# A change to a kernel

A Trainium2 kernel in raw Bass. Each change is traced through the code before it is run; then its result is given, and at the end why.

## The inputs

From the reference program:

~~~python
D_MODEL = 1024
BATCH = 1
SEQ = 256
DEPTH = 2
HEAD_DIM = 64
ROPE_DIM = HEAD_DIM // 4
ROPE_THETA = 500000.0
NORM_EPS = 1e-6
NEG_INF = -1e30
FORCE_SCORE = 1e6
MOBA_HEADS = D_MODEL // (2 * HEAD_DIM)
MOBA_BLOCK = 256
MOBA_TOPK = 3
MOBA_QCHUNK = 32
DIFF_HEADS = D_MODEL // (4 * HEAD_DIM)
DIFF_VDIM = 2 * HEAD_DIM
DIFF_QCHUNK = 128
MOBA_W = MOBA_HEADS * HEAD_DIM
DIFF_QK_W = DIFF_HEADS * 2 * HEAD_DIM
DIFF_V_W = DIFF_HEADS * DIFF_VDIM
EVEN_IN = 3 * MOBA_W + 2 * DIFF_QK_W + DIFF_V_W
EVEN_MIX = MOBA_W + DIFF_V_W
NSA_HEADS = D_MODEL // HEAD_DIM
NSA_GROUP = 4
NSA_KV_HEADS = NSA_HEADS // NSA_GROUP
CMP_BLOCK = 32
CMP_STRIDE = 16
CMP_HIDDEN = 256
SLC_BLOCK = 64
SLC_TOPN = 16
WINDOW = 512
NSA_QCHUNK = 16
NSA_Q_W = NSA_HEADS * HEAD_DIM
NSA_KV_W = NSA_KV_HEADS * HEAD_DIM
ODD_IN = NSA_Q_W + 6 * NSA_KV_W + 3 * NSA_HEADS
ODD_MIX = NSA_Q_W
MOE_GROUPS = 4
MOE_PER_GROUP = 4
MOE_EXPERTS = MOE_GROUPS * MOE_PER_GROUP
MOE_TOPK = 2
MOE_FF = 256
DEPTH_2 = 1
def setup_inputs(seed=0):
    out = dict(first_inputs(seed))
    for name, value in second_inputs(seed + 1).items():
        if name != "x":
            out[name + "_2"] = value
    return out
def setup_inputs(seed=0):
    import zlib
    import numpy as np
    out = dict(_drawn_inputs(seed))
    spreads = {}
    factors = {'norm1_g': 8.0,
     'norm2_g': 3.541,
     'ev_lambda': 8.0,
     'ev_subln_g': 6.379,
     'od_cmp_pos': 5.244,
     'od_cmp_b1': 8.0,
     'od_cmp_b2': 27.39,
     'moe_bg': 6.619,
     'moe_be': 8.0,
     'b_mod_2': 3.979,
     'conv_b_2': 5.006,
     'd_skip_2': 5.72,
     'ssd_norm_w_2': 6.205,
     'forget_b_2': 25.776,
     'b_router_group_2': 18.442,
     'b_router_expert_2': 56.318,
     'ln2_b_2': 2.822}
    for name, (base, spread) in spreads.items():
        noise = np.random.default_rng([zlib.crc32(name.encode()), seed]).standard_normal(out[name].shape)
        drawn = base * np.exp(spread * noise) if base else spread * noise
        out[name] = jnp.asarray(drawn.astype(out[name].dtype))
    for name, factor in factors.items():
        out[name] = (out[name] * factor).astype(out[name].dtype)
    return out
~~~

## The kernel

This version passes the check below. Parts that the changes do not touch are left out, as marked.

~~~python
import math
from contextlib import ExitStack
import numpy as np
import concourse.bass as bass
from concourse import mybir
F32 = mybir.dt.float32
F32R = mybir.dt.float32r
ALU = mybir.AluOpType
ACT = mybir.ActivationFunctionType
AX = mybir.AxisListType
P = 128
T = 256
TT = T // P
D = 1024
C = D // P
HD = 64
HALF_ROPE = 8
SCALE = HD ** -0.5
NEG = -1e30
RMS_EPS = 1e-6
LN_EPS = 1e-5
ALPHA = 2 ** 0.25
LAMBDA_INIT = 0.8 - 0.6 * math.exp(0.0)
NSLOT = 6
SLOT = 4096
# ... lines 26 to 33 stand in the diff
_n = 0
for _name, _k in PHASES:
    TILE[_name] = _n
    _n += _k
NTILES = _n
def tile_of(name, j):
    return TILE["wo_last"] if name == "wo" and j else TILE[name] + j
def mod_tile_of(G, k):
    return MOD_TILE[G] + k
LOADS_PER_TILE = {}
for _n in range(NTILES):
    LOADS_PER_TILE[_n] = 1
for _moe in ("moe0", "moe1"):
    for _n in range(TILE[_moe], TILE[_moe] + 16):
        LOADS_PER_TILE[_n] = 2
for _n in range(TILE["cmp"], TILE["cmp"] + 2):
    LOADS_PER_TILE[_n] = 1
def slot_of(n):
    return (n + 1) % NSLOT
LANDED = {}
_count = [0] * NSLOT
# ... lines 55 to 64 stand in the diff
                ("h2", 4), ("qkv1", 12), ("cmph", 1), ("att1", 48), ("h3", 4),
                ("h4", 4), ("xs", 4), ("btok", 1), ("gated", 4), ("qk2", 4), ("att2", 8),
                ("merged", 4), ("h5", 4)]
_n = 0
for _name, _k in TRANS_STAGES:
    TRANS[_name] = _n
    _n += _k
TRANS_END = {_name: TRANS[_name] + _k for _name, _k in TRANS_STAGES}
PROJ_STAGES = [("evin", 6, 1, 1), ("evout", 2, 0, 1), ("odin", 6, 1, 1), ("odout", 2, 0, 1),
               ("xbc", 4, 1, 1), ("z", 2, 1, 0), ("ssdo", 2, 1, 1),
               ("atto", 2, 0, 1), ("wo", 2, 0, 1)]
PROJ = {}
PROJ_ACT, PROJ_DVE = [], []
for _name, _k, _a, _d in PROJ_STAGES:
    PROJ[_name] = len(PROJ_ACT)
    for _ in range(_k):
        PROJ_ACT.append((PROJ_ACT[-1] if PROJ_ACT else 0) + _a)
        PROJ_DVE.append((PROJ_DVE[-1] if PROJ_DVE else 0) + _d)
QKV_STEP = [1 + (C * _u + C - 1) // 6 for _u in range(6)]
SOFT = {"att0": 0, "att1": 8, "att2": 24}
OTB = {"att0": 0, "att1": 8, "att2": 16}
ACT_ONCE = {_name: _n + 1 for _n, _name in enumerate(
    ["cact_ready", "lam_exp", "kcmp_out", "cscore_exp", "dt_exp", "dt_ln", "alog_exp"])}
NORMS = ["h0", "h1", "h2", "h3", "h4", "h5"]
# ... lines 89 to 106 left out
class Semaphores(dict):
# ... lines 108 to 116 left out
def emit(nc, ctx, p, rope_dram, out):
# ... lines 118 to 211 left out
    THIN = {"h1": 0, "h3": 1, "h4": 2, "h5": 3}
    FOUR_BANKS = {"h0": None, "h2": 4, "h4": 7, "gated": 8}
    def trans_bank(k):
        for name in FOUR_BANKS:
            if TRANS[name] <= k < TRANS_END[name]:
                return B[4 + k - TRANS[name]]
        return B[4 + k % 2]
    def trans_evacuated(eng, k):
        eng.wait_ge(s["tr_act"] if k % 2 == 0 else s["tr_dve"], k // 2 + 1)
    def stage_transposed(eng, name):
        for k in (TRANS_END[name] - 2, TRANS_END[name] - 1):
            if k >= 0:
                trans_evacuated(eng, k)
    def proj_evacuated(eng, m):
        if PROJ_ACT[m]:
            eng.wait_ge(s["proj_act"], PROJ_ACT[m])
        if PROJ_DVE[m]:
            eng.wait_ge(s["proj_dve"], PROJ_DVE[m])
# ... lines 230 to 239 stand in the diff
        at = BETWEEN[name]
        return at.get((j - 1, 1), ()) + at.get((j, 0), ())
    def mod_chunk_steps(name, t):
        if MOD_WORK[name] is None:
            return []
        g, steps = MOD_WORK[name]
        for n in steps:
            if t < n:
                units = range(4 * C * t // n, 4 * C * (t + 1) // n)
                return [(g, k, [a - C * k for a in units if a // C == k]) for k in range(4)
                        if any(a // C == k for a in units)]
            g, t = g + 1, t - n
        return []
    def mod_group_step(name, t, lag):
        if MOD_WORK[name] is None:
            return None
        g, steps = MOD_WORK[name]
# ... lines 257 to 265 left out
    def attention_items(stage_name):
# ... lines 267 to 276 left out
        if stage_name in ("att0", "att2"):
            v0 = 1024 if stage_name == "att0" else QKV_COL[2]
            for c in range(4):
                items.append(dict(
                    soft=u, tr=[k, k + 1], kind="plain", q=c, k=4 + c, gate=None, ot=o + c, ot_first=True,
                    pv=pair_pv(pb, [v0 + (2 * c + i) * HD for i in range(2)], o + c, True, True),
                    forget=2 * c if stage_name == "att2" else None, evac=(OT[:, c, :], B[(o + c) % 2][:, 0:T])))
                u, k = u + 1, k + 2
        if stage_name == "att0":
            for h in range(4):
# ... lines 287 to 293 left out
                items.append(dict(
# ... lines 295 to 297 left out
        if stage_name == "att1":
            for c in range(8):
                g, ot = c // 2, o + c
                for b, (kc0, voff) in enumerate(((16, 3072), (20, 3328))):
                    items.append(dict(
# ... lines 303 to 309 left out
                items.append(dict(
                    soft=None, tr=[k, k + 1], kind="cmp", h=2 * c, pv=pv, ot=ot, ot_first=False, gate=None, forget=None,
                    evac=(OT[:, c, :], B[ot % 2][:, 0:T])))
                k += 2
        return items
    ITEMS = {name: attention_items(name) for name in SOFT}
    ALL = [it for name in ("att0", "att1", "att2") for it in ITEMS[name]]
    READER = {it["soft"]: it["tr"][-1] for it in ALL if it["soft"] is not None}
    LAG = {"att0": 2, "att1": 2, "att2": 1}
    BUFFERS = {"att0": 3, "att1": 3, "att2": 2}
    SCORE_OF, SCORE_BEFORE = {}, {}
    _user = {}
    for _name in ("att0", "att1", "att2"):
        for it in ITEMS[_name]:
            if it["soft"] is not None:
                SCORE_OF[it["soft"]] = (it["soft"] - SOFT[_name]) % BUFFERS[_name]
                SCORE_BEFORE[it["soft"]] = _user.get(SCORE_OF[it["soft"]])
                _user[SCORE_OF[it["soft"]]] = it["soft"]
    PREV_PV = {}
    last_on = {}
    for n, it in enumerate(ALL):
        it["pvn"] = n
# ... lines 332 to 339 stand in the diff
                      wide_out_act=16, wide_out_dve=16, wide_summed=4, wide_added=4, slot_summed=1, slot_w_ready=1,
                      comb_parts=1, x_rounded=2, x_low_made=2)
    def past(name, i):
        return WIDE_COUNT[name] * i
    GATHERS = [(0, 0), (0, 1), (0, 2), (0, 3), (0, 4), (1, 0), (0, 5), (1, 1), (0, 6), (1, 2), (0, 7), (1, 3),
               (1, 4), (1, 5), (1, 6), (1, 7)]
    GATHERED = {it: n + 1 for n, it in enumerate(GATHERS)}
    H_NAME = {it: "wide_h_dve" if it[1] % 2 else "wide_h_act" for it in GATHERS}
    H_OUT = {it: n + 1 for par in range(2) for n, it in enumerate([g for g in GATHERS if g[1] % 2 == par])}
    GATHER_BANK = {it: (7 if it[1] % 2 else 4) if it[0] else 5 + it[1] % 2 for it in GATHERS}
    Pm_flat = Pm[:].rearrange("p a b -> p (a b)")
    PT_flat = PT[:].rearrange("p a b -> p (a b)")
    tmp_flat = tmp[:].rearrange("p a b -> p (a b)")
    dts_flat = dts[:].rearrange("p a b c -> p (a b c)")
    mask_rows, w2c_flat = mask384[:], w2c[:].rearrange("p a b c -> p (a b c)")
    NR, NO = 4, 2
    wide_h = [A_flat[:, 512 * c:512 * (c + 1)] for c in range(C)]
    x_low = A_parts_flat[:, 4 * D:6 * D].rearrange("p (a d) -> p a d", a=TT)
# ... lines 358 to 370 left out
    wT_small = [pb_parts[:, r // 4, 2 * D + T * (r % 4):2 * D + T * (r % 4 + 1)] for r in range(2 * NR)]
# ... lines 372 to 379 left out
    out_low_small = [A_parts_flat[:, 512 * r:512 * (r + 1)] for r in range(NR)]
# ... lines 381 to 388 left out
    wT = [pb_parts[:, r // 4, 2 * D + T * (r % 4 + 1):2 * D + T * (r % 4 + 2)] for r in range(2 * NR)]
# ... lines 390 to 394 left out
    out_high = [OT_parts_flat[:, 512 * r:512 * (r + 1)] for r in range(NR)] + [A_parts_flat[:, 3 * D:3 * D + 512]]
    out_low = [pb_parts[:, b // 2, 512 * (b % 2):512 * (b % 2 + 1)] for b in range(NR)] + [
# ... lines 397 to 420 left out
    def evacuate_p(eng, it, k, copy, done):
# ... lines 422 to 424 left out
        rows, width = (NCMP, T) if it["kind"] == "cmp" else (P, 384)
        copy(PT[0:rows, k % 2, 0:width], B[4 + k % 2][0:rows, 0:width]).then_inc(s[done], 1)
    def routing_exp(act, name):
        i = MOE[name]["idx"]
        act.wait_ge(s["route_shifted"], i + 1)
        nc.scalar.activation(rt[:, :, 0:2, :], rt[:, :, 0:2, :], ACT.Exp).then_inc(s["route_exp"], 1)
    def overflows(eng, name):
        i = MOE[name]["idx"]
# ... lines 433 to 436 left out
    def _(sp):
# ... lines 438 to 440 left out
        def load(n, slot, view, src, wait=True):
# ... lines 442 to 446 left out
        def columns(w, n0, col0, tiles):
            for j in range(tiles):
                n = n0 + j
                load(n, slot_of(n), kview(slot_of(n)),
                     w.rearrange("(c p) n -> p c n", p=P)[:, :, col0 + 512 * j:col0 + 512 * (j + 1)])
# ... lines 452 to 487 left out
        def moe_rest(name, wg, wu, wd):
            i, n_end = MOE[name]["idx"], TILE[name] + (48 if name == "moe2" else 24)
            F = wg.shape[-1]
            nk = F // P
            gv = wg.rearrange("e (c p) f -> e p c f", p=P)
            uv = wu.rearrange("e (c p) f -> e p c f", p=P)
            dv = wd.rearrange("e (k p) d -> e p k d", p=P)
            over = overflows(sp, name)
            with sp.If(over > 0):
                sp.wait_ge(tile_used, n_end)
                with sp.Fori(0, 16) as e:
                    sp.wait_ge(s[f"rest_used{i}"], e + 1)
                    for slot, v, n in ((0, gv, C), (1, uv, C), (2, dv, nk)):
                        dst = ring[slot][:, 0:n * v.shape[-1]].rearrange("p (c f) -> p c f", c=n)
                        sp.dma_start(dst, v[bass.ds(e, 1)].rearrange("o p c f -> (o p) c f")).then_inc(
                            s[f"rest_landed{i}"], 16)
                sp.wait_ge(s[f"rest_used{i}"], 17)
        columns(p["ada_w"][0], TILE["mod_a"], 0, 2)
        sp.dma_start(x[:], p["x"].rearrange("b (a q) d -> q (b a) d", q=P)).then_inc(s["x_loaded"], 16)
# ... lines 507 to 514 stand in the diff
        for j in range(2):
# ... lines 516 to 523 stand in the diff
        columns(p["w_in_2"][0], TILE["z"], 0, 2)
        columns(p["w_in_2"][0], TILE["qkv"], 3088, 3)
        columns(p["w_mod_2"][0], TILE["mod_gated"], 2048, 4)
        columns(p["w_ssd_o_2"][0], TILE["ssdo"], 0, 2)
        columns(p["w_in_2"][0], TILE["gates"], 4632, 4)
        n = TILE["atto"]
        load(n, slot_of(n), kview(slot_of(n), D), p["w_att_o_2"][0].rearrange("(c p) n -> p c n", p=P))
        columns(p["w_o_2"][0], TILE["wo"], 0, 1)
        columns(p["w_mod_2"][0], TILE["mod_merged"], 4096, 2)
        columns(p["w_o_2"][0], TILE["wo_last"], 512, 1)
        columns(p["w_mod_2"][0], TILE["mod_last"], 4096 + 1024, 2)
        moe_slices(p["w_gate_2"][0], p["w_up_2"][0], p["w_down_2"][0])
        moe_rest("moe2", p["w_gate_2"][0], p["w_up_2"][0], p["w_down_2"][0])
        for tt in range(TT):
            sp.wait_ge(s["result"], tt + 1)
            sp.dma_start(out.rearrange("b (a p) d -> p (b a) d", p=P)[:, tt, :], x[:, tt, :]).then_inc(s["stored"], 16)
        sp.wait_ge(s["stored"], 32)
    @block.gpsimd
    def _(pool):
# ... lines 543 to 612 left out
        for c0, j in ((0, 0), (512, 1), (1536, 3), (2048, 4)):
            rope(c0, PROJ["evin"] + j)
# ... lines 615 to 618 left out
        for c0, j in ((0, 0), (512, 1), (1024, 2), (2048, 3), (2560, 4)):
            rope(c0, PROJ["odin"] + j)
# ... lines 621 to 656 left out
    def _(act):
# ... lines 658 to 673 left out
        def small_group(j):
# ... lines 675 to 679 left out
            elif j == 2:
# ... lines 681 to 684 left out
            elif j == 3:
# ... lines 686 to 691 left out
            elif j == 4:
# ... lines 693 to 708 left out
        def thin_copied(hname):
            act.wait_ge(s["thin_made"], THIN[hname] + 1)
            a.copy(thin, B[2][:, 0:T]).then_inc(s["thin_out"], 1)
        def mod_out(G):
            n = MOD_TILES[G]
            tile_ready(act, mod_tile_of(G, n - 1))
            a.copy(mod_raw(G)[:, 0:P * n], B[MOD_RAW_BANK[G]][:, 0:P * n]).then_inc(s["mod_raw_out"], 1)
        def gate_rows(g):
# ... lines 717 to 720 left out
            elif g >= 2:
                act.wait_ge(s["proj_dve"], PROJ_DVE[PROJ["evout" if g == 2 else "odout"] + 1])
            a.copy(gate[:, 0:512], B[6][:])
            a.copy(gate[:, 512:1024], B[7][:]).then_inc(s["gate_rows"], 1)
        def modulated(layer, kind):
            shift, scale = 6 * layer + kind, 6 * layer + kind + 1
            def op(j, bank):
                if j < 2:
                    act.wait_ge(s["mod_ready"], 3 * layer + (3 if kind else 1))
# ... lines 730 to 746 left out
        def attention(name):
            items, lag = ITEMS[name], LAG[name]
            for t in range(len(items) + lag + 2):
# ... lines 750 to 753 left out
                G = mod_group_step(name, t, 0)
                if G is not None:
                    mod_out(G)
# ... lines 757 to 771 left out
                if name == "att2" and t < 4:
# ... lines 773 to 780 left out
        def rounded_pairs(name, tt, high):
            act.wait_ge(s["xn_ready"], MOE[name]["before"] + tt + 1)
            a.copy(pair_chunks(high[:, tt, :]), by_pairs(pb[:, tt, 0:D])).then_inc(s["x_rounded"], 1)
        def pairs_copied(name):
            act.wait_ge(s["pairs_made"], MOE[name]["idx"] + 1)
            a.copy(mod_pairs, B[4][:, 0:16]).then_inc(s["pairs_out"], 1)
        def small_act(name):
            i, n0 = MOE[name]["idx"], TILE[name]
# ... lines 789 to 793 left out
            def silu(half):
                for b in range(NR):
# ... lines 796 to 810 left out
            for b in range(NR):
# ... lines 812 to 816 left out
            for q in range(4):
                for b in range(NR):
                    if b == NR - 1:
                        tile_ready(act, n0 + 2 * C + 2 * q + 1)
                    else:
                        act.wait_ge(s["wide_down"], past("wide_down", i) + (NR - 1) * q + b + 1)
                    a.copy(out_high[b], B[b][:]).then_inc(s["wide_out_act"], 1)
            moe_rest_act(name)
        def moe_rest_act(name):
            i = MOE[name]["idx"]
# ... lines 827 to 837 left out
        def wide_act():
# ... lines 839 to 889 left out
            for q in range(4):
                for b in range(NR + 1):
                    if b < NR:
# ... lines 893 to 897 left out
        mod_out(0)
        trans_out("h0", modulated(0, 0))
        def to_A(j, bank):
            return a.copy(A[:, 2 * j:2 * j + 2, :], bank[:])
        for j in range(6):
            trans_out("qk0", to_A, groups=groups_in("evin", j))
            proj_out("evin", j, to_pb)
            small_group(j)
        trans_out("qk0", to_A, groups=(6, 7))
        act.wait_ge(s["lam_sums"], 1)
        a.activation(lam[:, 2:4], lam[:, 0:2], ACT.Exp).then_inc(s["act_once"], 1)
        attention("att0")
        gate_rows(0)
        trans_out("ob", lambda j, bank: a.activation(OT[:, 4 + 2 * j:6 + 2 * j, :], bank[:], ACT.Copy, scale=subc[:, 0:1]))
        trans_out("h1", modulated(0, 3), [0])
        gate_rows(1)
        tile_ready(act, tile_of("evout", 1))
        rounded_pairs("moe0", 0, x_high_small)
        trans_out("h1", modulated(0, 3), [1])
# ... lines 917 to 923 stand in the diff
        for kv in range(2):
            act.dma_start(b1c[CMP_ROWS[kv], :], p["od_cmp_b1"][0, kv].partition_broadcast(60)).then_inc(s["b1_loaded"], 16)
        trans_out("h2", modulated(1, 0))
        def odd_out(j, b0, b1):
            if j < 2:
                return a.copy(pb[:, 0, 512 * j:512 * (j + 1)], b0[:])
            return odd_kv(a.copy, j, 0, b0)
        for j in range(5):
            trans_out("qkv1", to_A, groups=groups_in("odin", j))
            proj_out("odin", j, odd_out)
        act.wait_ge(s["tail_ready"], 1)
        m = PROJ["odin"] + 5
        a.activation(gts[:, 0, :], B[2 * (m % 2)][:, 0:48], ACT.Sigmoid)
        a.activation(gts[:, 1, :], B[2 * (m % 2) + 1][:, 0:48], ACT.Sigmoid).then_inc(s["proj_act"], 1)
        for kv in range(2):
            act.wait_ge(s["hidden_biased"], kv + 1)
            a.activation(cmph[CMP_ROWS[kv], :], cmph[CMP_ROWS[kv], :], GELU).then_inc(s["hidden_done"], 1)
        trans_out("qkv1", to_A, groups=(8, 9, 10, 11))
        trans_out("cmph", lambda j, bank: a.copy(hidT_c, bank[:, 0:248]))
        act.wait_ge(s["kcmp_ready"], 1)
        a.activation(kcmpT[:], B[6][:, 0:60], ACT.Identity, bias=b2k[:, 0:1]).then_inc(s["act_once"], 1)
        act.wait_ge(s["cscore_shifted"], 1)
        a.activation(pc, pc, ACT.Exp).then_inc(s["act_once"], 1)
        attention("att1")
        gate_rows(2)
        trans_out("h3", modulated(1, 3), [0])
        gate_rows(3)
        act.wait_ge(s["proj_dve"], PROJ_DVE[PROJ["odout"] + 1])
        act.dma_start(rowp[:, 0, :], p["final_g"].partition_broadcast(P)).then_inc(s["rows_param"], 16)
        tile_ready(act, tile_of("odout", 1))
        rounded_pairs("moe1", 0, x_high_small)
        trans_out("h3", modulated(1, 3), [1])
# ... lines 956 to 962 stand in the diff
        thin_copied("h4")
        act.wait_ge(s["dt_abs"], 1)
        a.activation(dts[:, 1], dts[:, 1], ACT.Exp).then_inc(s["act_once"], 1)
        act.wait_ge(s["act_once"], ACT_ONCE["dt_exp"])
        a.activation(dts[:, 2], dts[:, 1], ACT.Ln, bias=1.0).then_inc(s["act_once"], 1)
        a.activation(cs[:, 3, 0:16], alog[:], ACT.Exp).then_inc(s["act_once"], 1)
        act.wait_ge(s["xT_padded"], 1)
        for j in range(4):
            proj_out("xbc", j, lambda j, b0, b1: a.copy(
                xT[:, 4 * j:4 * j + 2, 3:259], b0[:].rearrange("p (c t) -> p c t", t=T)))
            for cc in range(4 * j, 4 * j + 4):
                act.wait_ge(s["conv_done"], cc + 1)
                a.activation(xT[:, cc, 3:259], tmp[:, cc % 2, 0:T], ACT.Silu).then_inc(s["conv_act"], 1)
        act.wait_ge(s["cs_ready"], 1)
        a.activation(cs[:, 1, :], B[7][:, 32:64], ACT.Exp)
        a.activation(cs[:, 2, :], B[7][:, 0:32], ACT.Exp)
        a.copy(cs[:, 0, :], B[7][:, 0:32]).then_inc(s["cs_out"], 1)
# ... lines 980 to 1011 left out
        mod_out(7)
# ... lines 1013 to 1019 left out
        attention("att2")
# ... lines 1021 to 1023 left out
        mod_out(8)
# ... lines 1025 to 1031 left out
        mod_out(9)
# ... lines 1033 to 1035 left out
    def _(dve):
# ... lines 1037 to 1090 left out
        def mod_columns(G):
            dve.wait_ge(s["mod_turned"], G + 1)
            if G >= 8:
                kind = 8 + G
                step(v.tensor_tensor(modc[:, kind, :],
                                     B[MOD_TURN_BANK[G]][:, 0:2 * P].rearrange("p (b r) -> p b r", r=32)[:, :, 0],
                                     col("b_mod_2", 8 * (kind - 12), C), ALU.add))
                step(v.tensor_scalar(modc[:, kind, :], modc[:, kind, :], 1.0, None, ALU.add))
                v.memset(mark[:, 1:2], 0.0).then_inc(s["mod_ready"], 1)
                return
            layer, third = G // 3, G % 3
            dst = modc[:, 2 * G:2 * G + 2, :].rearrange("p a b -> p (a b)")
            bias = col("ada_b", 48 * layer + 16 * third, 16) if layer < 2 else col("b_mod_2", 16 * third, 16)
            step(v.tensor_tensor(dst, B[MOD_TURN_BANK[G]][:].rearrange("p (b r) -> p b r", r=32)[:, :, 0], bias, ALU.add))
            if layer < 2:
                if third != 1:
                    kind = 2 * G + (1 if third == 0 else 0)
                    gain = col("norm1_g" if third == 0 else "norm2_g", 8 * layer, C)
                    step(v.scalar_tensor_tensor(modc[:, kind, :], modc[:, kind, :], 1.0, gain, ALU.add, ALU.mult))
            else:
                part = {0: slice(2 * G + 1, 2 * G + 2), 1: slice(2 * G, 2 * G + 1), 2: slice(2 * G, 2 * G + 2)}[third]
                step(v.tensor_scalar(modc[:, part, :], modc[:, part, :], 1.0, None, ALU.add))
            v.memset(mark[:, 1:2], 0.0).then_inc(s["mod_ready"], 1)
        def attention(name, after_first=None):
            items, lag = ITEMS[name], LAG[name]
            for t in range(len(items) + lag + 2):
# ... lines 1117 to 1161 left out
                G = mod_group_step(name, t, 2)
                if G is not None:
                    mod_columns(G)
        def residual(name, gate, j, tt, alpha=None):
            layer = ("evout", "odout", "wo").index(name)
# ... lines 1167 to 1186 left out
        def residual_norm(name, gate, hname, op):
# ... lines 1188 to 1195 left out
            trans_out(hname, op, [0])
            norm_end(xn, x, 1, False, power).then_inc(s["xn_ready"], 1)
            trans_out(hname, op, [1])
# ... lines 1199 to 1204 left out
        def routing(name):
            i = MOE[name]["idx"]
# ... lines 1207 to 1235 left out
            n = MOE[name]["slots"]
# ... lines 1237 to 1248 left out
        def route_weights(name):
            i = MOE[name]["idx"]
# ... lines 1251 to 1265 left out
        def small_experts(name, gate):
            i, n0 = MOE[name]["idx"], TILE[name]
# ... lines 1268 to 1279 left out
            def hidden(half):
                for b in range(NR):
                    dve.wait_ge(s["wide_silu"], past("wide_silu", i) + NR * half + b + 1)
                    v.scalar_tensor_tensor(rows_small[b], rows_small[b], slot_w[:, NR * half + b:NR * half + b + 1],
                                           B[b][:, 256:512], ALU.mult, ALU.mult).then_inc(s["wide_hid"], 1)
            def turned(half):
                dve.wait_ge(s["wide_turned"], past("wide_turned", i) + 2 * half + 2)
                v.tensor_copy(hidT_small[half][1], B[7][:]).then_inc(s["wide_hid_dve"], 1)
            def low(q):
                for b in range(NR):
                    dve.wait_ge(s["wide_out_act"], past("wide_out_act", i) + NR * q + b + 1)
                    v.tensor_tensor(out_low_small[b], B[b][:], out_high[b].bitcast(F32),
                                    ALU.subtract).then_inc(s["wide_out_dve"], 1)
            def added(j):
                cols_j = slice(512 * j, 512 * (j + 1))
                for tt in range(TT):
                    dve.wait_ge(s["wide_summed"], past("wide_summed", i) + 2 * j + tt + 1)
                    step(v.tensor_tensor(tmp[:, tt, :], B[5 - j + tt][:], gate[:, cols_j], ALU.mult))
                    xs = x[:, tt, cols_j]
# ... lines 1299 to 1305 stand in the diff
                        route_weights(name)
                        comb_split()
                    if it == (0, 7):
                        slot_columns()
                    if it == (1, C - 1):
                        hidden(0)
                    gathered(*it)
            turned(0)
            hidden(1)
            turned(1)
            low(0)
            low(1)
            dve.wait_ge(s["gate_rows"], 2 * i + 2)
            added(0)
            low(2)
            over = overflows(dve, name)
            low(3)
            added(1)
            moe_rest_dve(name, gate, over)
            v.memset(mark[:, 3:4], 0.0).then_inc(s["moe_added"], 1)
        def moe_rest_dve(name, gate, over):
            i, n = MOE[name]["idx"], MOE[name]["slots"]
# ... lines 1328 to 1366 left out
        more = dict(count=dts_flat[:, 0:16], over=dts_flat[:, 16:32],
# ... lines 1368 to 1431 left out
        def wide_experts(gate):
# ... lines 1433 to 1440 left out
            mod_columns(9)
# ... lines 1442 to 1466 left out
            def hidden(half):
                for b in range(4):
                    dve.wait_ge(s["wide_silu"], past("wide_silu", 2) + 5 * half + b + 1)
                    dve.wait_ge(s["wide_inputs"], past("wide_inputs", 2) + 8 * half + 4 + b + 1)
                    v.scalar_tensor_tensor(rows_h[b], rows_h[b], slot_w[:, NR * half + b:NR * half + b + 1], B[b][:],
# ... lines 1472 to 1508 left out
            for q in range(4):
# ... lines 1510 to 1512 left out
                for b in range(NR + 1):
# ... lines 1514 to 1527 left out
        for t, (tile, n, col0, bank) in enumerate(COL_TILES):
# ... lines 1529 to 1535 left out
        mod_columns(0)
# ... lines 1537 to 1542 left out
        for j in range(6):
            trans_out("qk0", to_A, groups=groups_in("evin", j))
            proj_out("evin", j, to_pb)
# ... lines 1546 to 1549 left out
        attention("att0")
# ... lines 1551 to 1564 left out
        residual_norm("evout", gate1, "h1", modulated(0, 3))
        routing("moe0")
        small_experts("moe0", gate2)
# ... lines 1568 to 1583 left out
        for j in range(5):
            trans_out("qkv1", to_A, groups=groups_in("odin", j))
# ... lines 1586 to 1591 left out
            proj_out("odin", j, odd_out)
        v.memset(mark[:, 1:2], 0.0).then_inc(s["proj_dve"], 1)
        dve.wait_ge(s["b1_loaded"], 32)
        tile_ready(dve, TILE["cmp"] + 1)
# ... lines 1596 to 1623 left out
        attention("att1", compressed_softmax)
        residual_norm("odout", gate1, "h3", modulated(1, 3))
        routing("moe1")
        small_experts("moe1", gate2)
# ... lines 1628 to 1725 left out
        mod_columns(7)
# ... lines 1727 to 1737 left out
        attention("att2")
# ... lines 1739 to 1773 left out
        mod_columns(8)
# ... lines 1775 to 1794 left out
    def _(pe):
# ... lines 1796 to 1809 left out
        def token_transposes(name, src, ready, before, col0=0, tiles=range(TT)):
            for tt in tiles:
                pe.wait_ge(s[ready], before + tt + 1)
                if tt and FOUR_BANKS.get(name):
                    pe.wait_ge(s["mod_ready"], FOUR_BANKS[name])
# ... lines 1815 to 1828 left out
        def project(name, tiles, lhs, first=0, turned=None, between=None):
            for j in range(first, tiles):
# ... lines 1831 to 1834 left out
                for tt in range(TT):
# ... lines 1836 to 1841 left out
                    if tt == 0 and name in ("evout", "odout", "wo"):
# ... lines 1843 to 1847 left out
        def mod_tile(G, k, chunks=range(C)):
            if k == 0 and chunks[0] == 0 and G:
                pe.wait_ge(s["mod_raw_out"], G)
            w = landed_tile(mod_tile_of(G, k))
            c0 = C if G >= 6 else 0
            for c in chunks:
                for q in range(4):
                    ins = mm(B[MOD_RAW_BANK[G]][32 * q:32 * (q + 1), k * P:(k + 1) * P],
                             cact[:, c0 + c:c0 + c + 1].broadcast_to([P, 32]), w[:, c, q * P:(q + 1) * P],
                             start=c == 0, stop=c == C - 1)
            if chunks[-1] == C - 1:
                ins.then_inc(tile_used, 1)
        def mod_turn(G):
            pe.wait_ge(s["mod_raw_out"], G + 1)
            if G:
                pe.wait_ge(s["mod_ready"], G)
            for k in range(MOD_TILES[G]):
                ins = nc.tensor.transpose(B[MOD_TURN_BANK[G]][:, k * P:(k + 1) * P],
                                          mod_raw(G)[:, k * P:(k + 1) * P], ident[:])
            ins.then_inc(s["mod_turned"], 1)
        def mod_group(G):
            for k in range(4):
                mod_tile(G, k)
            mod_turn(G)
        def gate_spread(g):
            pe.wait_ge(s["mod_ready"], 10 if g == 5 else 3 * (g // 2) + (3 if g % 2 else 2))
# ... lines 1874 to 1880 left out
        def attention(name):
            items, lag = ITEMS[name], LAG[name]
            for t in range(len(items) + lag + 1):
# ... lines 1884 to 1902 left out
                G = mod_group_step(name, t, 1)
                if G is not None:
                    mod_turn(G)
                for step in mod_chunk_steps(name, t):
                    mod_tile(*step)
# ... lines 1908 to 1916 left out
                if name == "att2" and t < 4:
# ... lines 1918 to 1925 left out
                if 0 <= t - lag < len(items):
                    it = items[t - lag]
                    for i, k in enumerate(it["tr"]):
                        bank = B[4 + k % 2]
                        trans_evacuated(pe, k - 2)
                        if it["kind"] == "cmp":
# ... lines 1932 to 1943 left out
        def thin_products(w, n, hname, tts=(0, 1)):
            if 0 in tts:
                mm(B[2][:, 0:T], zeros[:], bc(ident[:], 1, [P, 2, P]), start=True, stop=True)
            for tt in tts:
                for g in range(2):
                    trans_evacuated(pe, TRANS[hname] + 2 * tt + g)
# ... lines 1950 to 1955 left out
        def thin_folded(bank, n, hname):
            pe.wait_ge(s["thin_out"], THIN[hname] + 1)
# ... lines 1958 to 1960 left out
        def router(i, hname):
            if i == 0:
                pe.wait_ge(s["small_loads"], 16 * NSMALL)
            thin_products(wr[i], 20, hname, (1,))
            thin_folded(B[7], 20, hname).then_inc(s["router_ready"], 1)
# ... lines 1966 to 1979 left out
        def small_experts(name):
            i, n0 = MOE[name]["idx"], TILE[name]
# ... lines 1982 to 2002 left out
                ins.then_inc(s["wide_gathered"], 1)
            def slot_sums():
                pe.wait_ge(s["comb_parts"], past("comb_parts", i) + 1)
                h_out(1, 1)
                for r in range(2 * NR):
                    for tt in range(TT):
                        ins = mm(B[7][:, 4 * r:4 * (r + 1)], wide_sel[:, tt, P * r:P * (r + 1)],
                                 comb_parts[:, tt, :, 2 * r:2 * (r + 1)], start=tt == 0, stop=tt == TT - 1)
                ins.then_inc(s["slot_summed"], 1)
            def inputs(half, k, quad):
                n = n0 + C * half + 2 * k + quad
                pe.wait_ge(landed[slot_of(n)], LANDED[n])
                w = ring[slot_of(n)][:].rearrange("p (e g r f) -> p e g r f", e=4, g=2, r=2)
                for r in range(2):
                    c = 2 * k + r
                    h_out(half, c)
                    for pair in range(2):
# ... lines 2020 to 2027 stand in the diff
                                     w[:, 2 * pair + odd, :, r, :], start=c == 0, stop=c == C - 1)
                        if r and pair:
                            ins.then_inc(tile_used, 1)
                        elif c == C - 1:
                            ins.then_inc(s["wide_inputs"], 1)
            def weights(b):
                if b >= 2:
                    pe.wait_ge(s["wT_out"], past("wT_out", i) + b - 1)
                for j in range(2):
                    for tt in range(TT):
                        ins = nc.tensor.transpose(
                            B[5 + b % 2][:, T * j + P * tt:T * j + P * (tt + 1)],
                            wide_sel[:, tt, P * (2 * b + j):P * (2 * b + j + 1)].bitcast(F32), ident[:])
                ins.then_inc(s["wT_ready"], 1)
            def turn(half):
                if half == 0:
                    h_out(1, C - 2)
# ... lines 2045 to 2048 left out
                pe.wait_ge(s["wide_hid"], past("wide_hid", i) + NR * (half + 1))
                for k in range(2):
                    for r in range(NR):
# ... lines 2052 to 2054 left out
            def down(q, k):
# ... lines 2056 to 2062 left out
                for r in range(NR):
                    if k == 0 and q == 0:
                        pe.wait_ge(s["wide_hid"], past("wide_hid", i) + NR + r + 1)
                    elif k == 0:
                        pe.wait_ge(s["wide_out_dve"], past("wide_out_dve", i) + NR * (q - 1) + r + 1)
# ... lines 2068 to 2070 left out
                                 w[:, 2 * r + b, :], start=k == 0, stop=k == 1)
                    if r == NR - 1:
                        ins.then_inc(tile_used, 1)
                    elif k:
                        ins.then_inc(s["wide_down"], 1)
            def scatter(q):
                j, half = q // 2, q % 2
                if q == 0:
                    pe.wait_ge(s["wT_out"], past("wT_out", i) + 4)
                for tt in range(TT):
                    if q == 2 and tt:
                        pe.wait_ge(s["wide_added"], past("wide_added", i) + 1)
                    for r in range(NR):
                        for l, part in enumerate((out_high, out_low_small)):
                            if tt == 0:
                                pe.wait_ge(s["wide_out_dve" if l else "wide_out_act"],
                                           past("wide_out_act", i) + NR * q + r + 1)
                            ins = mm(B[5 - j + tt][:], wT_small[NR * half + r][:, P * tt:P * (tt + 1)], part[r],
# ... lines 2089 to 2103 stand in the diff
                    if k < C // 2 - 1:
                        gather(0, 2 * k + 2 + quad)
                    inputs(0, k, quad)
                    if k:
                        gather(1, 2 * (k - 1) + quad)
                    if (k, quad) == (2, 0):
                        slot_sums()
            for c in (C - 2, C - 1):
                gather(1, c)
            for n in range(C):
                inputs(1, n // 2, n % 2)
                if n < NR:
                    weights(n)
                if n == NR:
                    turn(0)
            down(0, 0)
            turn(1)
            down(0, 1)
# ... lines 2122 to 2127 left out
        def moe_rest_pe(name):
            i, large = MOE[name]["idx"], name == "moe2"
# ... lines 2130 to 2167 left out
        def wide_experts():
# ... lines 2169 to 2189 left out
            def slot_sums():
                pe.wait_ge(s["comb_parts"], past("comb_parts", 2) + 1)
                pe.wait_ge(s["more_h_dve"], C // 2)
                for r in range(2 * NR):
# ... lines 2194 to 2205 left out
            def inputs(p, k, quad):
# ... lines 2207 to 2212 left out
                for r in range(2):
# ... lines 2214 to 2216 left out
                    for pair in range(2):
# ... lines 2218 to 2221 left out
                        elif c == 0 and b == NR - 1:
                            pe.wait_ge(s["mod_ready"], 10)
# ... lines 2224 to 2275 left out
            def down(q, k):
# ... lines 2277 to 2282 left out
                for r in range(NR):
# ... lines 2284 to 2298 left out
                if k % 2:
# ... lines 2300 to 2302 left out
                    elif k == 1:
# ... lines 2304 to 2310 left out
            def scatter(q):
# ... lines 2312 to 2316 left out
                for tt in range(TT):
                    if q == 2:
                        pe.wait_ge(s["wide_added"], past("wide_added", 2) + tt + 1)
                    for r in range(NR + 1):
                        turned = (wT[NR * half + r] if r < NR else wT_more[half])[:, P * tt:P * (tt + 1)]
                        for i, part in enumerate((out_high, out_low)):
                            if tt == 0:
                                pe.wait_ge(s["wide_out_dve" if i else "wide_out_act"], past("wide_out_act", 2) + 5 * q + r + 1)
                            ins = mm(B[5 + tt][:], turned, part[r], start=half + r + i == 0,
                                     stop=half == 1 and r + i == NR + 1)
# ... lines 2327 to 2330 left out
            for k in range(2):
                mod_tile(9, k)
# ... lines 2333 to 2335 left out
            mod_turn(9)
# ... lines 2337 to 2379 left out
        mod_tile(0, 0)
# ... lines 2381 to 2383 left out
        mod_tile(0, 1)
        mod_tile(0, 2)
# ... lines 2386 to 2388 left out
        mod_tile(0, 3)
        mod_turn(0)
        pe.wait_ge(s["constants"], 2)
        def qk_group(g):
            pe.wait_ge(s["roped"], g // 2 + 1)
            transposes("qk0", from_tokens(pb, lambda c: P * c if c < 8 else 1536 + P * (c - 8)), [g])
        project("evin", 6, hT, turned="h0", between=qk_group)
        stage_transposed(pe, "qk0")
        proj_evacuated(pe, PROJ["evin"] + 5)
        attention("att0")
        gate_spread(0)
        pe.wait_ge(s["ot_out"], 8)
        assert PROJ["evout"] % 2 == 0
        w = landed_tile(tile_of("evout", 0))
        for tt in range(TT):
            for c in range(4):
                mm(B[tt][:], OT[:, c, tt * P:(tt + 1) * P], w[:, c, :], start=c == 0, stop=False)
        pe.wait_ge(s["ob_ready"], 1)
        transposes("ob", from_tokens(pb))
        stage_transposed(pe, "ob")
        for tt in range(TT):
            for c in range(4, C):
                ins = mm(B[tt][:], OT[:, c, tt * P:(tt + 1) * P], w[:, c, :], start=False, stop=c == C - 1)
            ins.then_inc(tile_used if tt else s["proj_half"], 1)
        pe.wait_ge(s["mod_ready"], 3)
        project("evout", 2, OT, 1)
        token_transposes("h1", xn, "xn_ready", 2, tiles=[0])
        gate_spread(1)
        pe.wait_ge(s["small_loads"], 16 * NSMALL)
        thin_products(wr[0], 20, "h1", (0,))
        token_transposes("h1", xn, "xn_ready", 2, tiles=[1])
        pe.wait_ge(s["gate_rows"], 2)
        small_experts("moe0")
        pe.wait_ge(s["moe_added"], 1)
        token_transposes("h2", xn, "xn_ready", 4)
        def qkv_group(g):
            pe.wait_ge(s["roped"], 4 + (1, 1, 2, 2, 3, 3, 3, 3, 4, 4, 5, 5)[g])
            transposes("qkv1", from_tokens(pb), [g])
        project("odin", 5, hT, turned="h2", between=qkv_group)
        m = PROJ["odin"] + 5
        bank_pair_free(m)
        for tt in range(TT):
            for c in range(C):
                ins = mm(B[2 * (m % 2) + tt][:, 0:48], hT[:, c, tt * P:(tt + 1) * P], w48[:, c, :],
                         start=c == 0, stop=c == C - 1)
        ins.then_inc(s["tail_ready"], 1)
        proj_evacuated(pe, PROJ["odin"] + 4)
        pe.wait_ge(s["blocks_ready"], 2)
        w_cmp = []
        for kv in range(2):
            n = TILE["cmp"] + kv
# ... lines 2440 to 2449 left out
        proj_evacuated(pe, PROJ["odin"] + 5)
# ... lines 2451 to 2459 left out
        ins.then_inc(s["kcmp_ready"], 1)
        for g in range(4):
            for k in range(2):
                ins = mm(B[7][0:NCMP, g * HD:(g + 1) * HD], hT4(1, k)[:, g, :], w2c[:, k, 2, :],
                         start=k == 0, stop=k == 1)
        ins.then_inc(s["vcmp_ready"], 1)
        pe.wait_ge(s["act_once"], ACT_ONCE["kcmp_out"])
        pe.wait_ge(s["vcmp_out"], 1)
        for tt in range(TT):
            for h in range(16):
                rows = slice((h % 2) * HD, (h % 2 + 1) * HD)
                slot = 8 * tt + h // 2
                ins = mm(B[6 + h % 2][:, slot * NCMP:(slot + 1) * NCMP],
                         A[rows, h // 2, tt * P:(tt + 1) * P], kcmpT[rows, (h // 4) * NCMP:(h // 4 + 1) * NCMP],
                         start=True, stop=True)
        ins.then_inc(s["cscore_ready"], 1)
        pe.wait_ge(s["cscore_out"], 1)
        attention("att1")
        gate_spread(2)
        pe.wait_ge(s["ot_out"], 16)
        pe.wait_ge(s["mod_ready"], 6)
        project("odout", 2, OT)
        token_transposes("h3", xn, "xn_ready", 6, tiles=[0])
        gate_spread(3)
        thin_products(wr[1], 20, "h3", (0,))
        token_transposes("h3", xn, "xn_ready", 6, tiles=[1])
        pe.wait_ge(s["gate_rows"], 4)
        small_experts("moe1")
        pe.wait_ge(s["moe_added"], 2)
        token_transposes("h4", xn, "xn_ready", 8)
        thin_products(wdf, 24, "h4")
        for j in range(4):
            m = PROJ["xbc"] + j
            w = landed_tile(TILE["xbc"] + j)
            if j >= 2:
                bank_pair_free(m)
            for a in range(4):
                for c in range(C):
                    ins = mm(B[2 * (m % 2) + a // 2][:, (a % 2) * T:(a % 2 + 1) * T], w[:, c, a * P:(a + 1) * P],
                             hT[:, c, :], start=c == 0, stop=c == C - 1)
            ins.then_inc(tile_used, 1)
# ... lines 2501 to 2583 left out
        attention("att2")
# ... lines 2585 to 2601 left out
        for k in range(2):
            mod_tile(8, k)
        project("wo", 2, OT, 1)
        mod_turn(8)
        token_transposes("h5", xn, "xn_ready", 10, tiles=[0])
        pe.wait_ge(s["mod_ready"], 9)
# ... lines 2608 to 2610 left out
_NAMES = ("x c norm1_g norm2_g final_g ada_w ada_b ev_w_in ev_w_out ev_lambda ev_subln_g od_w_in od_w_out "
          "od_cmp_pos od_cmp_w1 od_cmp_b1 od_cmp_w2 od_cmp_b2 moe_wg moe_bg moe_we moe_be moe_w_gate moe_w_up "
          "moe_w_down c_2 w_mod_2 b_mod_2 w_in_2 conv_w_2 conv_b_2 dt_bias_2 a_log_2 d_skip_2 ssd_norm_w_2 "
# ... lines 2614 to 2637 left out
~~~

## The check

Each version is built for the chip and then run in the instruction-level simulator with its race detector on. The run must end, and the outputs must be finite and agree with the reference within bounds. A version can fail by a data race, a semaphore race, a deadlock, NaN or inf, wrong values, a read of memory that it has not written, or a refusal by the build. The simulator fills memory that was never written with NaN and refuses most reads of bytes that still belong to an earlier tile.

## Change 1, to the kernel above

~~~diff
--- before.py
+++ after.py
@@ -26,8 +26,8 @@
 NEARLY, NSMALL = 5, 25
 NCMP = (T - 32) // 16 + 1
 GELU = ACT.Gelu_apprx_tanh
-PHASES = [("mod_a", 4), ("evin", 6), ("mod_b", 8), ("evout", 2), ("mod_h2", 4), ("moe0", 24),
-          ("odin", 5), ("cmp", 2), ("mod_c", 8), ("odout", 2), ("mod_h4", 4), ("moe1", 24),
+PHASES = [("mod_a", 4), ("evin", 6), ("mod_b", 12), ("evout", 2), ("moe0", 24),
+          ("odin", 5), ("cmp", 2), ("mod_c", 12), ("odout", 2), ("moe1", 24),
           ("xbc", 4), ("z", 2), ("qkv", 3), ("mod_gated", 4), ("ssdo", 2), ("gates", 4), ("atto", 1),
           ("wo", 1), ("mod_merged", 2), ("wo_last", 1), ("mod_last", 2), ("moe2", 48)]
 TILE = {}
@@ -55,10 +55,10 @@
 for _n in range(NTILES):
     _count[slot_of(_n)] += 16 * LOADS_PER_TILE[_n]
     LANDED[_n] = _count[slot_of(_n)]
-MOD_TILE = [TILE["mod_a"], TILE["mod_b"], TILE["mod_b"] + 4, TILE["mod_h2"], TILE["mod_c"], TILE["mod_c"] + 4,
-            TILE["mod_h4"], TILE["mod_gated"], TILE["mod_merged"], TILE["mod_last"]]
+MOD_TILE = [TILE["mod_a"], TILE["mod_b"], TILE["mod_b"] + 4, TILE["mod_b"] + 8, TILE["mod_c"], TILE["mod_c"] + 4,
+            TILE["mod_c"] + 8, TILE["mod_gated"], TILE["mod_merged"], TILE["mod_last"]]
 MOD_TILES = [4] * 8 + [2, 2]
-MOD_RAW_BANK = [2, 2, 2, 3, 2, 2, 3, 7, 7, 3]
+MOD_RAW_BANK = [2, 2, 2, 2, 2, 2, 2, 7, 7, 3]
 MOD_TURN_BANK = [3, 3, 3, 3, 3, 3, 3, 6, 6, 3]
 TRANS = {}
 TRANS_STAGES = [("h0", 4), ("qk0", 8), ("att0", 12), ("ob", 2), ("h1", 4),
@@ -230,10 +230,10 @@
     def tile_ready(eng, n):
         eng.wait_ge(tile_used, n + 1)
     def mod_raw(G):
-        if G in (3, 6, 7, 8, 9):
+        if G in (7, 8, 9):
             return Pm[:].rearrange("p a b -> p (a b)")[:, 0:512]
         return hT[:, 2 * (G % 2):2 * (G % 2) + 2, :].rearrange("p a t -> p (a t)")
-    MOD_WORK = {"att0": (1, (4, 4)), "att1": (4, (12, 12)), "att2": None}
+    MOD_WORK = {"att0": (1, (3, 3, 3)), "att1": (4, (8, 8, 8)), "att2": None}
     BETWEEN = {"evin": {(2, 0): (0, 1), (2, 1): (2, 3), (4, 0): (4,), (4, 1): (5,), (5, 1): (6, 7)},
                "odin": {(2, 0): (0, 1), (2, 1): (2, 3), (3, 0): (4, 5), (3, 1): (6, 7)}}
     def groups_in(name, j):
@@ -332,8 +332,8 @@
         for k in it["tr"]:
             PREV_PV[k] = last_on.get(k % 2)
             last_on[k % 2] = n
-    MOE = {"moe0": dict(idx=0, slots=64, hname="h1", before=2, mod=3),
-           "moe1": dict(idx=1, slots=64, hname="h3", before=6, mod=6),
+    MOE = {"moe0": dict(idx=0, slots=64, hname="h1", before=2),
+           "moe1": dict(idx=1, slots=64, hname="h3", before=6),
            "moe2": dict(idx=2, slots=64, hname="h5", before=10)}
     WIDE_COUNT = dict(wide_gathered=16, wide_h_act=8, wide_h_dve=8, wide_inputs=4, wide_silu=8, wide_hid=8,
                       wide_turned=4, wide_hid_act=2, wide_hid_dve=2, wT_ready=4, wT_out=4, wide_down=12,
@@ -507,8 +507,8 @@
         columns(p["ada_w"][0], TILE["mod_a"] + 2, 1024, 2)
         columns(p["ev_w_in"][0], TILE["evin"], 0, 6)
         columns(p["ada_w"][0], TILE["mod_b"], 2048, 8)
+        columns(p["ada_w"][1], TILE["mod_b"] + 8, 0, 4)
         columns(p["ev_w_out"][0], TILE["evout"], 0, 2)
-        columns(p["ada_w"][1], TILE["mod_h2"], 0, 4)
         moe_small("moe0", p["moe_w_gate"][0], p["moe_w_up"][0], p["moe_w_down"][0])
         moe_rest("moe0", p["moe_w_gate"][0], p["moe_w_up"][0], p["moe_w_down"][0])
         columns(p["od_w_in"][0], TILE["odin"], 0, 5)
@@ -516,8 +516,8 @@
             n = TILE["cmp"] + j
             load(n, slot_of(n), kview(slot_of(n), 256), p["od_cmp_w1"][0, j].rearrange("(r p) f -> p r f", p=P))
         columns(p["ada_w"][1], TILE["mod_c"], 2048, 8)
+        columns(p["w_mod_2"][0], TILE["mod_c"] + 8, 0, 4)
         columns(p["od_w_out"][0], TILE["odout"], 0, 2)
-        columns(p["w_mod_2"][0], TILE["mod_h4"], 0, 4)
         moe_small("moe1", p["moe_w_gate"][1], p["moe_w_up"][1], p["moe_w_down"][1])
         moe_rest("moe1", p["moe_w_gate"][1], p["moe_w_up"][1], p["moe_w_down"][1])
         columns(p["w_in_2"][0], TILE["xbc"], 1024, 4)
@@ -917,7 +917,6 @@
         thin_copied("h1")
         rounded_pairs("moe0", 1, x_high_small)
         pairs_copied("moe0")
-        mod_out(3)
         routing_exp(act, "moe0")
         small_act("moe0")
         act.wait_ge(s["moe_added"], 1)
@@ -956,7 +955,6 @@
         thin_copied("h3")
         rounded_pairs("moe1", 1, x_high_small)
         pairs_copied("moe1")
-        mod_out(6)
         routing_exp(act, "moe1")
         small_act("moe1")
         trans_out("h4", modulated(2, 0))
@@ -1299,7 +1297,6 @@
                     v.tensor_tensor(xs, xs, tmp[:, tt, :], ALU.add).then_inc(s["wide_added"], 1)
                     dve.wait_ge(s["wide_added"], past("wide_added", i) + 2 * j + tt + 1)
                     step(v.bn_stats(stats[:, tt, j, :], xs))
-            mod_columns(MOE[name]["mod"])
             for it in GATHERS:
                 if it[1] % 2:
                     if it == (0, 3):
@@ -2020,8 +2017,6 @@
                         b = 2 * quad + pair
                         if half and c == 0:
                             pe.wait_ge(s["wide_hid"], past("wide_hid", i) + b + 1)
-                        elif c == 0 and b == NR - 1:
-                            pe.wait_ge(s["mod_ready"], MOE[name]["mod"] + 1)
                         for odd in range(2):
                             slot = P * b + 64 * odd
                             ins = mm(B[b][64 * odd:64 * (odd + 1), :], wide_h[c][:, slot:slot + 64],
@@ -2089,15 +2084,10 @@
                                      start=half + r + l == 0, stop=half == 1 and r + l == NR)
                     if half:
                         ins.then_inc(s["wide_summed"], 1)
-            G = MOE[name]["mod"]
             router(i, MOE[name]["hname"])
             pairs(i)
-            for k in range(3):
-                mod_tile(G, k)
             places(i)
-            mod_tile(G, 3)
             gather(0, 0)
-            mod_turn(G)
             gather(0, 1)
             for k in range(C // 2):
                 for quad in range(2):
~~~

### Trace

1. The hunks in order.
- PHASES: mod_b and mod_c grow from 8 to 12 tiles; mod_h2 and mod_h4 vanish.
- MOD_TILE follows. MOD_RAW_BANK for G=3 and G=6 goes from 3 to 2; MOD_TURN_BANK stays 3.
- `mod_raw`: G=3 and G=6 move from Pm to hT. MOD_WORK becomes (3,3,3) and (8,8,8).
- MOE loses `mod`.
- SP loads: the four tiles of G=3 come before evout, those of G=6 before odout.
- ACT loses `mod_out(3)` and `mod_out(6)`. DVE loses `mod_columns(MOE[name]["mod"])`.
- PE loses the `mod_ready` wait in `inputs`, and the mod tiles and turn in `small_experts`.

2. Tile numbers. Old: mod_a 0-3, evin 4-9, mod_b 10-17, evout 18-19, mod_h2 20-23, moe0 from 24. New: mod_b 10-21, evout 22-23, moe0 from 24. The second layer shifts alike: 8+2+4 becomes 12+2. SP order is mod_b 8 tiles, `TILE["mod_b"] + 8` 4 tiles, evout 2. PE uses groups 1, 2, 3 in att0 and then evout, so `tile_used` rises in tile order. LOADS_PER_TILE is by name, and LANDED is recomputed from `slot_of`. This closes.

3. Work split. A group is 4*C = 32 units. For n=3, t=0 takes 0-9, t=1 takes 10-20, t=2 takes 21-31. `k = a // C`, so every k is issued from c=0 to c=7 in order, split between steps. `mod_tile` starts with `c == 0` and stops at c=7, and only `chunks[-1] == C - 1` increments `tile_used`. For n=8, each step takes 4 units: half a tile, also legal.

4. Does the last group fit the loops? att0 has 12 transposes and 8 softmaxes, consistent with 8 items; PE runs t=0..10, ACT and DVE 0..11. G=3 is multiplied at t=6..8. The body of `mod_group_step` is left out. A hit on the group's last step plus lag gives ACT 8, PE 9, DVE 10; a hit one later gives 9, 10, 11. Both fit. att1 has 48 transposes at two per item, 24 items: PE runs to 26, ACT and DVE to 27. G=6 multiplies at 16..23, its turn is at 24 or 25, its columns at 25 or 26. This fits too.

5. Raw bank 2 reuse. `mod_tile(3, 0)` waits `mod_raw_out` >= 3, which `mod_out(2)` supplies. `mod_turn(2)` waits for the same count. The copy from bank 2 ends before PE writes it again. Closed, likewise for G=6 with count 6.

6. hT reuse. `mod_raw(3)` is hT[:, 2:4], last used by G=1. ACT writes it after `tile_ready(act, mod_tile_of(G, n - 1))`. The last G=3 tile follows `mod_turn(1)` on PE, and the Trainium skill, TensorE page, states that matmuls complete in program order. The transpose of G=1 has therefore finished reading. G=6 against G=4 in hT[:, 0:2] is the same. h1 and h3 rewrite hT only after PE transposes that follow the turns. Closed.

7. Turn bank 3 between groups. `mod_turn(3)` waits `mod_ready` >= 3, given by `mod_columns(2)`, at DVE step 7 or 8, two steps before PE's turn. No cycle with item work shows: DVE at that step needs earlier PE steps. `mod_turn(6)` waits 6, given by G=5. Closed inside attention.

8. Operands of the moved groups. G=3 is layer 1, third 0: modc 6 and 7. G=6 writes modc 12 and 13. Those rows are separate from layer 0 and layer 1 rows read meanwhile. `c0 = C if G >= 6` reads the second half of cact; its making is left out, and attention is well after the start. Consumers wait 4 for h2 and 7 for h4, reached earlier now. `gate_spread(1)` waits 3 and `gate_spread(3)` waits 6, still meaning G=2 and G=5. Closed.

9. The removed wait in `inputs`. It guarded B[3] against the turn in the MoE. Before the MoE, B[3] is now last written by evout tile 1 (m=7, banks 2 and 3), read by DVE `residual`; xn and `xn_ready` follow, and PE waits for that in `token_transposes`. B[2] holds the thin product, and `thin_folded` waits `thin_out`. B[3] no longer carries mod data there. The removed wait is not missed at this place. mod_raw_out and mod_ready counts stay one per group in order.

10. After att0, who protects B[3] from evout tile 1? PE now has G=3 turned into B[3], read by DVE in `mod_columns(3)`: `B[MOD_TURN_BANK[G]][:]`. PE then writes tile m=7 into banks 2 and 3. The line before it is `pe.wait_ge(s["mod_ready"], 3)`. Count 3 is G=0, 1, 2, which was the last turn before the change. The read of G=3 signals count 4. So this wait no longer covers the read. PE also waits `ob_ready` 1; if DVE raises it after its attention loop, the read is ordered by it. The producer stands in left-out lines.

11. After att1 the same. odin takes m=8..13, so odout takes 14 and 15; m=15 writes B[2] and B[3]. PE waits are `ot_out` 16 and `mod_ready` 6. Previously 6 was exactly G=5, whose turn ended att1. Now G=6 is last; its DVE read of B[3] signals 7. `gate_spread(2)` waits only 5 and writes B[6], B[7]. `bank_pair_free` concerns projections, by its name, and its body is left out. There is no `ob_ready` here. Remaining cover: `ot_out` 16, if DVE raises it after step 25 or 26. If ACT raises it, DVE can still be in the first operation of `mod_columns(6)` when PE writes B[3].

12. Size of that window. `mod_columns(6)` stands at the end of a DVE step, after that step's transpose evacuations. PE's last pv needs only evacuations that may precede it. tile 14 is 16 matmuls, then tile 15 starts. A race detector needs an ordering, not a gap in time. The Trainium skill, PSUM page, says two engines on one bank and quadrant at once raise `PSUM_COLLISION`, and reader data is corrupted.

13. Weighing. Tiles, raw bank, hT, step counts and thresholds of consumers close. The open place is bank 3 behind `pe.wait_ge(s["mod_ready"], 6)`, and less so behind the wait for 3: both kept thresholds that fitted the old last group, while the turn of one further group was moved ahead of them. The printed lines give no other certain edge from `mod_columns(6)` to odout tile 1; `ot_out` could give it if DVE makes it. The forecast is a data race on B[3], with a real chance that the hidden `ot_out` producer closes it.

Verdict before the run: it fails with a data race (chance of passing: 42 in 100).

### Result

The version failed with a data race.

~~~text
PsumBankConflict: PSUM bank conflict (core 0): PE WRITE(bank3) and the earlier DVE READ(bank3) both use PSUM bank 3, partitions 0-31, and nothing orders them: the earlier instruction is DVE instruction #560 and engine PE is only synchronized with DVE instructions through #559.
Prior Instruction I-3185 : DVE TensorTensor wait:S[mod_turned]>=7 out=[dt.float32@modc_set+96:[[144, 128], [1, 16]]] in=[dt.float32@bank3_set:[[512, 128], [32, 16]], dt.float32@cols_set+128:[[384, 128], [1, 16]]] op=AluOpType.add  update:S[dve_step]++1
Current Instruction I-7278 :  PE Matmult out=[dt.float32@bank3_set:[[512, 128], [1, 512]]] in=[dt.float32@ring_set+12288:[[24576, 128], [1, 512]], dt.float32@OT_set+128:[[2048, 128], [1, 128]]] start_tensor_calc=True stop_tensor_calc=False tile_size=(128, 128) tile_position=(0, 0) 
~~~

## Trying a fix

Step 11 found this: DVE's `mod_turned` >= 7 read of bank3 into modc+96 is G=6, and PE's write from ring+12288 and OT+128 is odout tile 1, `tt` 1. The kept wait for 6 covers G=5; PE needs 7. Step 10's evout wait needs 4.

~~~diff
--- before.py
+++ after.py
@@ -2401,5 +2401,5 @@
                 ins = mm(B[tt][:], OT[:, c, tt * P:(tt + 1) * P], w[:, c, :], start=False, stop=c == C - 1)
             ins.then_inc(tile_used if tt else s["proj_half"], 1)
-        pe.wait_ge(s["mod_ready"], 3)
+        pe.wait_ge(s["mod_ready"], 4)
         project("evout", 2, OT, 1)
         token_transposes("h1", xn, "xn_ready", 2, tiles=[0])
@@ -2468,5 +2468,5 @@
         gate_spread(2)
         pe.wait_ge(s["ot_out"], 16)
-        pe.wait_ge(s["mod_ready"], 6)
+        pe.wait_ge(s["mod_ready"], 7)
         project("odout", 2, OT)
         token_transposes("h3", xn, "xn_ready", 6, tiles=[0])
~~~

`mod_columns` raises `mod_ready` once per group after its read of B[3], so counts 4 and 7 order G=3 and G=6 before the projections. Both turns are issued inside `attention`, ahead of the waits, so no cycle arises. The wait for 4 may repeat an edge already present. The remaining risk is a second fault behind this one, most likely in hT or bank 2, or a left-out consumer; steps 5 and 6 hold in the printed lines. Chance of passing: 88 in 100.

The patched version passed the check.

The passing run confirms that the wait for 7 orders DVE's read of B[3] before odout tile 1; the patched version was not run on a chip. It cures the fault and keeps all three groups in each of att0 and att1. The wait gives up any overlap of the projection, tile 0 included, with `mod_columns(6)`. The wait for 4 before evout was not tested alone, and the failing run reported nothing there, so its need is not proven.

## Why change 1 failed

`mod_columns(G)` ends by raising `mod_ready` to G + 1, after its read of the turn bank, so a wait on `mod_ready` protects that bank only when it counts the last group turned before it. Before the change G=5 was the last turn ahead of odout, so 6 sufficed, and G=6 was covered in the MoE by `MOE[name]["mod"] + 1`.

A chip is exposed: the Trainium skill's PSUM page says two engines on one bank and quadrant at once raise `PSUM_COLLISION` and corrupt reads. Whether they overlap in time is not run.

The trace in hindsight. The forecast was right. Step 11 decided it: "Now G=6 is last; its DVE read of B[3] signals 7" against a wait for 6. Steps 10 and 11 left open the left-out producers of `ob_ready` and `ot_out`, and the body of `bank_pair_free`. The result settles that none of the odout waits covers the read. For evout, the run went past it to odout with no report, so another edge, likely `ob_ready`, ordered the G=3 read; the patched version raises that wait to 4 as well. Step 4 rested on the left-out body of `mod_group_step`.

To carry over. When one more group of work is moved ahead of a stage that reuses its PSUM bank, recompute the count threshold guarding that stage: a wait kept from the old last group does not order the new last group's read, which is then safe only if another edge orders it.
